# Rebalancing small steps between the Scalar, Vector and Pool engines: attention sink column, next-to-last router score sum, index conversion and first final-norm tile

A Trainium2 kernel in raw Bass, reviewed for correctness before it was run.

## The reference

~~~python
import jax, jax.numpy as jnp
from jax import lax
import numpy as np
D_MODEL = 1024
BATCH = 1
SEQ = 512
DEPTH = 1
N_META = 16
BLOCK = 128
N_PAD = BLOCK - N_META
HG_HEADS = 4
HG_DK = 128
HG_DV = 128
HG_WIDTH = HG_HEADS * HG_DK
AT_QHEADS = 8
AT_KVHEADS = 2
AT_GROUP = AT_QHEADS // AT_KVHEADS
AT_HDIM = 64
AT_WIDTH = AT_QHEADS * AT_HDIM
AT_KV_WIDTH = AT_KVHEADS * AT_HDIM
WINDOW = 128
IN_COLS = 4 * HG_WIDTH + AT_WIDTH + 2 * AT_KV_WIDTH + 2 * D_MODEL
PK_HEADS = 8
N_KEYS = 128
N_EXPERTS = N_KEYS * N_KEYS
D_QUERY = 256
D_HALF = D_QUERY // 2
TOPK = 16
TOK_BLOCK = 256
EPS = 1e-6
kernel_name = "hybrid_hgrn2_swa_sink_peer_block"
def _rmsnorm(x, g):
    xf = x.astype(jnp.float32)
    y = xf * lax.rsqrt(jnp.mean(xf * xf, axis=-1, keepdims=True) + EPS)
    return (y * g.astype(jnp.float32)).astype(x.dtype)
def _hgrn2(q, f_logit, v, lb):
    B, L = q.shape[:2]
    lb = lb.reshape(HG_HEADS, HG_DK).astype(jnp.float32)
    f = lb + (1.0 - lb) * jax.nn.sigmoid(f_logit.astype(jnp.float32))
    logf = jnp.log(f)
    k = 1.0 - f
    pad = ((0, 0), (N_PAD, 0), (0, 0), (0, 0))
    qf = jnp.pad(q.astype(jnp.float32), pad)
    logf = jnp.pad(logf, pad)
    k = jnp.pad(k, pad)
    vf = jnp.pad(v.astype(jnp.float32), pad)
    nc = (L + N_PAD) // BLOCK
    def to_chunks(t):
        return t.reshape(B, nc, BLOCK, HG_HEADS, t.shape[-1]).transpose(1, 0, 3, 2, 4)
    causal = jnp.tril(jnp.ones((BLOCK, BLOCK), dtype=bool))[:, :, None]
    def step(S, inp):
        qc, lc, kc, vc = inp
        A = jnp.cumsum(lc, axis=2)
        diff = A[:, :, :, None, :] - A[:, :, None, :, :]
        decay = jnp.where(causal, jnp.exp(jnp.where(causal, diff, 0.0)), 0.0)
        scores = jnp.einsum('bhtsd,bhsd->bhts', qc[:, :, :, None, :] * decay, kc)
        o = (jnp.einsum('bhts,bhse->bhte', scores, vc)
             + jnp.einsum('bhtd,bhde->bhte', qc * jnp.exp(A), S))
        A_end = A[:, :, -1:, :]
        S = (jnp.exp(A_end[:, :, 0, :])[..., None] * S
             + jnp.einsum('bhsd,bhse->bhde', kc * jnp.exp(A_end - A), vc))
        return S, o
    S0 = jnp.zeros((B, HG_HEADS, HG_DK, HG_DV), jnp.float32)
    _, o = lax.scan(step, S0, (to_chunks(qf), to_chunks(logf), to_chunks(k), to_chunks(vf)))
    o = o.transpose(1, 0, 3, 2, 4).reshape(B, nc * BLOCK, HG_HEADS, HG_DV)
    return o[:, N_PAD:]
def _swa_sinks(q, k, v, sinks):
    B, L = q.shape[:2]
    P = L + N_PAD
    nb = P // BLOCK
    pad = ((0, 0), (N_PAD, 0), (0, 0), (0, 0))
    qb = jnp.pad(q, pad).reshape(B, nb, BLOCK, AT_KVHEADS, AT_GROUP, AT_HDIM)
    kp = jnp.pad(k, pad).reshape(B, nb, BLOCK, AT_KVHEADS, AT_HDIM)
    vp = jnp.pad(v, pad).reshape(B, nb, BLOCK, AT_KVHEADS, AT_HDIM)
    def band(t):
        prev = jnp.pad(t, ((0, 0), (1, 0), (0, 0), (0, 0), (0, 0)))[:, :-1]
        return jnp.concatenate([prev, t], axis=2)
    kb, vb = band(kp), band(vp)
    km, vm = k[:, :N_META], v[:, :N_META]
    scale = AT_HDIM ** -0.5
    s_band = jnp.einsum('bnqhgd,bnshd->bnhgqs', qb, kb).astype(jnp.float32) * scale
    s_meta = jnp.einsum('bnqhgd,bmhd->bnhgqm', qb, km).astype(jnp.float32) * scale
    qpos = jnp.arange(nb * BLOCK).reshape(nb, BLOCK) - N_PAD
    kpos = qpos[:, :1] - BLOCK + jnp.arange(2 * BLOCK)[None, :]
    band_mask = ((kpos[:, None, :] >= N_META)
                 & (kpos[:, None, :] <= qpos[:, :, None])
                 & (qpos[:, :, None] - kpos[:, None, :] < WINDOW))
    meta_mask = jnp.arange(N_META)[None, None, :] <= qpos[:, :, None]
    neg = jnp.finfo(jnp.float32).min
    s_band = jnp.where(band_mask[None, :, None, None], s_band, neg)
    s_meta = jnp.where(meta_mask[None, :, None, None], s_meta, neg)
    s_sink = jnp.broadcast_to(
        sinks.reshape(AT_KVHEADS, AT_GROUP).astype(jnp.float32)[None, None, :, :, None, None],
        s_band.shape[:-1] + (1,))
    p = jax.nn.softmax(jnp.concatenate([s_band, s_meta, s_sink], axis=-1), axis=-1)
    p_band = p[..., :2 * BLOCK].astype(v.dtype)
    p_meta = p[..., 2 * BLOCK:2 * BLOCK + N_META].astype(v.dtype)
    o = (jnp.einsum('bnhgqs,bnshd->bnqhgd', p_band, vb)
         + jnp.einsum('bnhgqm,bmhd->bnqhgd', p_meta, vm))
    return o.reshape(B, P, AT_WIDTH)[:, N_PAD:]
def _peer(h, w_q, subkeys, u, v):
    B, L, D = h.shape
    T = B * L
    Tp = -(-T // TOK_BLOCK) * TOK_BLOCK
    t = jnp.pad(h.reshape(T, D), ((0, Tp - T), (0, 0))).reshape(Tp // TOK_BLOCK, TOK_BLOCK, D)
    def block(xb):
        q = (xb @ w_q).reshape(TOK_BLOCK, PK_HEADS, 2, D_HALF)
        s = jnp.einsum('thcd,hcnd->thcn', q, subkeys).astype(jnp.float32)
        sv, si = lax.top_k(s, TOPK)
        cand = sv[:, :, 0, :, None] + sv[:, :, 1, None, :]
        cand_idx = si[:, :, 0, :, None] * N_KEYS + si[:, :, 1, None, :]
        top_s, pos = lax.top_k(cand.reshape(TOK_BLOCK, PK_HEADS, TOPK * TOPK), TOPK)
        idx = jnp.take_along_axis(cand_idx.reshape(TOK_BLOCK, PK_HEADS, TOPK * TOPK), pos, axis=-1)
        g = jax.nn.softmax(top_s, axis=-1)
        a = jax.nn.gelu(jnp.einsum('td,thkd->thk', xb, u[idx]).astype(jnp.float32), approximate=False)
        w = (g * a).astype(xb.dtype)
        return jnp.einsum('thk,thkd->td', w, v[idx])
    out = lax.map(block, t)
    return out.reshape(Tp, D)[:T].reshape(B, L, D)
def setup_inputs(seed: int = 0) -> dict:
    key = jax.random.key(seed)
    ks = jax.random.split(key, 17)
    f32 = jnp.float32
    nrm = lambda k, shape, s: jax.random.normal(k, shape, f32) * s
    return {
        "x": nrm(ks[0], (BATCH, SEQ, D_MODEL), 1.0),
        "meta_tokens": nrm(ks[1], (N_META, D_MODEL), 1.0),
        "mix_norm_g": 1.0 + nrm(ks[2], (DEPTH, D_MODEL), 0.02),
        "w_in": nrm(ks[3], (DEPTH, D_MODEL, IN_COLS), D_MODEL ** -0.5),
        "b_gate": nrm(ks[4], (DEPTH, 2 * D_MODEL), 0.02),
        "hg_lb_logits": nrm(ks[5], (DEPTH + 1, HG_WIDTH), 0.1),
        "hg_norm_g": 1.0 + nrm(ks[6], (DEPTH, HG_HEADS * HG_DV), 0.02),
        "attn_sinks": nrm(ks[7], (DEPTH, AT_QHEADS), 0.5),
        "w_branch_hg": nrm(ks[8], (DEPTH, HG_HEADS * HG_DV, D_MODEL), (HG_HEADS * HG_DV) ** -0.5),
        "w_branch_attn": nrm(ks[9], (DEPTH, AT_WIDTH, D_MODEL), AT_WIDTH ** -0.5),
        "w_out": nrm(ks[10], (DEPTH, D_MODEL, D_MODEL), D_MODEL ** -0.5),
        "ffn_norm_g": 1.0 + nrm(ks[11], (DEPTH, D_MODEL), 0.02),
        "peer_w_q": nrm(ks[12], (DEPTH, D_MODEL, PK_HEADS * D_QUERY), D_MODEL ** -0.5),
        "peer_subkeys": nrm(ks[13], (DEPTH, PK_HEADS, 2, N_KEYS, D_HALF), D_HALF ** -0.5),
        "peer_u": nrm(ks[14], (DEPTH, N_EXPERTS, D_MODEL), D_MODEL ** -0.5),
        "peer_v": nrm(ks[15], (DEPTH, N_EXPERTS, D_MODEL), 0.5),
        "final_norm_g": 1.0 + nrm(ks[16], (D_MODEL,), 0.02),
    }
def reference(x, meta_tokens, mix_norm_g, w_in, b_gate, hg_lb_logits, hg_norm_g, attn_sinks,
              w_branch_hg, w_branch_attn, w_out, ffn_norm_g, peer_w_q, peer_subkeys,
              peer_u, peer_v, final_norm_g):
    B = x.shape[0]
    h = jnp.concatenate(
        [jnp.broadcast_to(meta_tokens[None].astype(x.dtype), (B, N_META, D_MODEL)), x], axis=1)
    L = h.shape[1]
    lbs = jnp.cumsum(jax.nn.softmax(hg_lb_logits.astype(jnp.float32), axis=0), axis=0)
    sizes = (HG_WIDTH, HG_WIDTH, HG_WIDTH, HG_HEADS * HG_DV, AT_WIDTH, AT_KV_WIDTH, AT_KV_WIDTH, D_MODEL, D_MODEL)
    offsets = [int(o) for o in np.cumsum(sizes)[:-1]]
    for l in range(DEPTH):
        y = _rmsnorm(h, mix_norm_g[l])
        z = y @ w_in[l]
        hq, hf, hi, hgate, aq, ak, av, ga, gb = jnp.split(z, offsets, axis=-1)
        o_hg = _hgrn2(hq.reshape(B, L, HG_HEADS, HG_DK), hf.reshape(B, L, HG_HEADS, HG_DK),
                      hi.reshape(B, L, HG_HEADS, HG_DV), lbs[l])
        o_hg = _rmsnorm(o_hg, hg_norm_g[l].reshape(HG_HEADS, HG_DV)).astype(h.dtype)
        o_hg = o_hg.reshape(B, L, HG_HEADS * HG_DV) * jax.nn.silu(hgate)
        o_at = _swa_sinks(aq.reshape(B, L, AT_QHEADS, AT_HDIM), ak.reshape(B, L, AT_KVHEADS, AT_HDIM),
                          av.reshape(B, L, AT_KVHEADS, AT_HDIM), attn_sinks[l])
        gl = (jnp.concatenate([ga, gb], axis=-1) + b_gate[l]).astype(jnp.float32)
        g_hg = jax.nn.sigmoid(gl[..., :D_MODEL]).astype(h.dtype)
        g_at = jax.nn.sigmoid(gl[..., D_MODEL:]).astype(h.dtype)
        m = g_hg * (o_hg @ w_branch_hg[l]) + g_at * (o_at @ w_branch_attn[l])
        h = h + m @ w_out[l]
        h = h + _peer(_rmsnorm(h, ffn_norm_g[l]), peer_w_q[l], peer_subkeys[l], peer_u[l], peer_v[l])
    return _rmsnorm(h, final_norm_g)[:, N_META:]
_drawn_inputs = setup_inputs
def setup_inputs(seed=0):
    import zlib
    import numpy as np
    out = dict(_drawn_inputs(seed))
    spreads = {}
    factors = {'b_gate': 4.14, 'hg_norm_g': 2.715, 'attn_sinks': 61.629, 'final_norm_g': 8.19}
    for name, (base, spread) in spreads.items():
        noise = np.random.default_rng([zlib.crc32(name.encode()), seed]).standard_normal(out[name].shape)
        drawn = base * np.exp(spread * noise) if base else spread * noise
        out[name] = __import__('jax').numpy.asarray(drawn.astype(out[name].dtype))
    for name, factor in factors.items():
        out[name] = (out[name] * factor).astype(out[name].dtype)
    return out
~~~

## The kernel before

This version passed the check below.

Parts that the change does not touch are left out, as marked.

~~~python
from contextlib import ExitStack
import concourse.bass as bass
from concourse import mybir
F32 = mybir.dt.float32
F32R = mybir.dt.float32r
U32 = mybir.dt.uint32
BF16 = mybir.dt.bfloat16
ALU = mybir.AluOpType
ACT = mybir.ActivationFunctionType
AX_X = mybir.AxisListType.X
P = 128
D = 1024
DC = D // P
TOK = 512
TT = TOK // P
META = 16
LEN = META + TOK
EPS = 1e-6
HH = 4
CH = 32
HALF = CH // 2
NCH = TOK // CH
NBLK = LEN // HALF
TINY = 1e-37
AQ = 8
HD = 64
BAND = 2 * P
KEYS = BAND + META
HIDDEN = -1e30
RH = 8
RS = 2 * RH
NK = 128
TOP = 16
PAIRS = [TOP // (a + 1) for a in range(TOP)]
STARTS = [sum(PAIRS[:a]) for a in range(TOP)]
CAND = sum(PAIRS)
LOWEST = -3.0e38
Z_META = 10
Z_REST = 12
N_Z = Z_META + Z_REST
N_GATE = 16
T_GATE = N_Z
T_BRANCH = T_GATE + N_GATE
T_OUT = T_BRANCH + DC
T_KEYS = T_OUT + DC
T_WQ = T_KEYS + 2
N_TILES = T_WQ + RS
HELD = (5, 6, 7)
DENSE = TOK - P
DTILES = TT - 1
GRP = 4
NGRP = NK // GRP
GT = 32
NPIECE = DENSE // GT
BATCH = 8
PB = GT // BATCH
EXTRA = GT
XP = EXTRA // GT
UCOLS = DENSE - EXTRA
UP = UCOLS // GT
QUAD = P // GT
PIECES = [*range(XP, NPIECE), *range(XP)]
NBATCH = DENSE // BATCH
NMAIN = UCOLS // BATCH
XBATCH = NBATCH - NMAIN
FILL = (5, 5, 6)
GROUP = len(FILL)
U_TOP = 20
LAG = 56
NGROUP = NMAIN // GROUP
U_FILL = 2 * NGROUP + 1
LOOPED = 4
U_AFTER = LAG - U_TOP - U_FILL
NPAIR = NK - LAG
assert NMAIN % GROUP == 2 and U_TOP % 2 == 0 and NPAIR % 2 == 0
SUMS_POS, SUMS_I, SUMS_J = U_TOP - 6, U_TOP - 5, U_TOP - 3
U_BY_POOL = LAG - 4
G_FIRST = 12
ITEMS = 2 * P
SLOTS = 4
ITEMS_FIRST = SLOTS
DOTS = 32
FIN_LOAD = NK - 13
FIN_AT = NK - 4
GATES_TURN = 24
GATES_HG = 24
GATES_MID = 8
GATES_AT = 256
HEADS = TT * AQ // 2
HD_AT = 2
TURNED = 12
SPAN = LEN // 2
XSUM_AT = 4
SQUARES_FIRST = 6
SCAN_AT = 9
WARM = (9, 0, 2, 0)
PER = P // CH
assert GATES_TURN + TT * GATES_HG + GATES_MID + GATES_AT == N_GATE * 3 * DC
EARLY = 2 * P
SPLIT = (("hi", "hi"), ("hi", "lo"), ("lo", "hi"))
# ... lines 101 to 125 left out
def build(nc, xT, x, params, sinks, ffn_g, final_g, wstream, uT, u, v, gates_dram, acc_dram, out):
    ctx = ExitStack()
    with ctx:
        BASE = 16512
        def at(name, shape, dt, offset):
            return nc.alloc_sbuf_tensor_at(name, shape, dt, offset=BASE + offset)
        def sem(name):
            return ctx.enter_context(nc.semaphore(name))
# ... lines 134 to 254 left out
            return t.rearrange("p (c t) -> p c t", t=GT)
        stores = [tokens_in_pieces(act0[:, i]) for i in range(16)] + [tokens_in_pieces(act2[:, i]) for i in range(9)]
        ACC_STORES = range(16, 25)
        ACC_BACK = (NK - 12, NK - 10, NK - 8)
        stores += [tokens_in_pieces(act3[0][:])]
        stores += [act4[:, 0:UP, i * GT:(i + 1) * GT] for i in range((P + EXTRA) // GT)]
        HOLE_STORES = range(26, len(stores))
        stores += [tokens_in_pieces(act1[:, i]) for i in range(19)] + [tokens_in_pieces(act3[1][:])]
        stores += [tokens_in_pieces(act0[:, i]) for i in range(16, 19)]
        stores += [tokens_in_pieces(act3[i][:]) for i in (2, 3)]
        assert len(stores) == LAG
        def stored_act(n):
            return stores[n % LAG]
        ps = ctx.enter_context(nc.psum_tensor("ps", [P, 8, 512], F32))
        vec, poo = sem("vec"), sem("poo")
        names = """g_first avm_ok akx_ok ones_ok par_in sink_in acc_in fin_in consts early_in early_in1 early_hi early_lo xsq_ok xadd_ok xsum_ok sd_ok rstd_ok z_copied gate_copied yhi_ok y_ok w_hi w_lo w_used z_out
            gate_out lb_exp lb_max f_sig og_sig hg_ok tr_mm tr_out_v tr_out_s upd_mm state_ok wsc_mm within_ok
            o_mm o_sum osd_ok on_ok ot_mm gate_sig ohg_f ohg_hi ohg_ok asc_mm amax aexp anorm atr_mm atr_out apv_mm
            oat_hi oat_ok br_f m_hi m_ok acc_mm ffn_in acc_ok ss_ok ysd_ok ynat_ok ht_mm ht_hi ht_ok q_hi q_ok s_mm s_out s_half
            s_used tops_ok topf_ok step_ok cand_ok soft soft_exp gate_ok pos_ok posb_mm isteps_ok jsteps_ok isum_mm jsum_mm ei_ok ej_ok gidx_ok
            ei_mm gate_mm ej_mm lanes_ok ti_ok tj_ok tg_ok hot_ok g_mm g_out
            ynx_in gx_ok wx_gelu wx_ok wx_mm acc_out acc_back u_hi u_lo v_hi v_lo u_mm gelu_ok prod_ok aw_hi aw_ok v_mm o2_mm o2_out item_ok dots_gelu dots_ok
            fss_ok fsd_ok fin_ok stored"""
        S = {n: sem(n) for n in names.split()}
        w_in, g_store, u_in, v_in, gm_in = ([sem(f"{n}{k}") for k in range(2)] for n in ("w_in", "g_store", "u_in", "v_in", "gm_in"))
        row_in = [sem(f"row_in{s}") for s in range(SLOTS)]
        xt_in = [sem(f"xt_in{c}") for c in range(DC)]
        block = ctx.enter_context(nc.Block())
        words = [ps[:, bank, :].bitcast(BF16) for bank in (2, 3)]
        ji_words, hm_words = (words[k][:, 0:2 * DENSE].rearrange("p (a t) -> p a t", a=2) for k in range(2))
        def lo_words(first, last):
# ... lines 286 to 295 left out
        def _(sp):
            sp.dma_start(raw[:, 0, 0:EARLY], wstream[0, :, 0:EARLY]).then_inc(S["early_in"], 16)
            sp.dma_start(xt[:, 0, :], xT[:, 0, :]).then_inc(xt_in[0], 16)
            sp.dma_start(par[:], params).then_inc(S["par_in"], 16)
            sp.dma_start(raw[:, 1, 0:EARLY], wstream[1, :, 0:EARLY]).then_inc(S["early_in1"], 16)
            sp.dma_start(xt[:, 1, :], xT[:, 1, :]).then_inc(xt_in[1], 16)
            sp.dma_start(raw[:, 0, EARLY:D], wstream[0, :, EARLY:D]).then_inc(w_in[0], 16)
            sp.dma_start(xt[:, 2, :], xT[:, 2, :]).then_inc(xt_in[2], 16)
            sp.dma_start(raw[:, 1, EARLY:D], wstream[1, :, EARLY:D]).then_inc(w_in[1], 16)
            for c in range(3, DC):
                sp.dma_start(xt[:, c, :], xT[:, c, :]).then_inc(xt_in[c], 16)
            sp.dma_start(sink[:], sinks.to_broadcast([P, AQ])).then_inc(S["sink_in"], 16)
            with sp.Fori(1, N_TILES // 2, 1) as it:
                for k in range(2):
                    sp.wait_ge(S["w_lo"], it * 2 + (k - 1))
                    sp.dma_start(raw[:, k, :], wstream[bass.ds(it * 2 + k, 1)].rearrange("o p d -> p (o d)")
                                 ).then_inc(w_in[k], 16)
            def load_u(n, block=None):
                sp.dma_start(uraw[:, n % 2, :], uT[n] if block is None else block).then_inc(u_in[n % 2], 16)
            for k in range(2):
                sp.wait_ge(S["w_lo"], N_TILES - 1 + k)
                load_u(k)
            with sp.Fori(1, U_TOP // 2 + 1, 1) as it:
# ... lines 319 to 380 left out
        def _(pool):
# ... lines 382 to 400 left out
            def split_lo(n, k, dst):
                pool.wait_ge(S["w_hi"], n + 1)
                pool.tensor_tensor(dst["lo"], raw[:, k, :], dst["hi"].bitcast(F32), ALU.subtract).then_inc(S["w_lo"], 1)
            def slot(k):
                return {part: w[part][:, k, :] for part in w}
            pool.wait_ge(S["w_lo"], 3)
            def scale_blocks(first, last, dst, shift, copied, ok):
                with pool.Fori(first // 2, last // 2, 1) as it:
# ... lines 409 to 415 left out
            split_lo(4, 0, slot(0))
            pool.wait_ge(S["rstd_ok"], 1)
            for k in range(4):
                if k == 3:
                    split_lo(5, 1, slot(1))
                pool.wait_ge(S["z_copied"], k + 1)
                own = zm[:, k:k + 1, :]
                pool.tensor_tensor(own, own, rstd[:].unsqueeze(1), ALU.mult).then_inc(S["z_out"], 1)
            scale_blocks(4, 8, zr, 4, "z_copied", "z_out")
            scale_blocks(8, 14, zm, 4, "z_copied", "z_out")
            scale_blocks(14, N_Z, zr, 10, "z_copied", "z_out")
            scale_blocks(T_GATE, T_BRANCH, gates, T_GATE, "gate_copied", "gate_out")
            with pool.Fori(T_BRANCH // 2 + 1, (T_OUT + HELD[0] - 1) // 2, 1) as it:
                for k in range(2):
                    split_lo(it * 2 + k, k, slot(k))
            pool.wait_ge(S["w_lo"], T_KEYS)
            for k in range(2):
                split_lo(T_KEYS + k, k, {p: keys[p][:, k * RH:(k + 1) * RH, :].rearrange("p r n -> p (r n)") for p in keys})
            def score_sum(r):
                pool.wait_ge(S["s_half"], r + 1)
                need(pool, S["s_used"], r - 1)
                own = halfscore[:, r % 2]
                pool.tensor_tensor(score[:, r % 2], own[:, :, 0, :], own[:, :, 1, :], ALU.add).then_inc(S["s_out"], 1)
            for n in range(RS):
                split_lo(T_WQ + n, n % 2, slot(n % 2))
                if n >= 3:
                    score_sum(n - 3)
            score_sum(RS - 3)
            def u_split(n):
                pool.wait_ge(S["u_hi"], n + 1)
                pool.tensor_tensor(uw["lo"][:, n % 2, :], uraw[:, n % 2, :], uw["hi"][:, n % 2, :].bitcast(F32),
                                   ALU.subtract).then_inc(S["u_lo"], 1)
            def gather_x(q):
                need(pool, S["item_ok"], q - SLOTS + 1)
                pool.indirect_dma_start(out=rows[q % SLOTS][:], out_offset=None, in_=u,
                                        in_offset=bass.IndirectOffsetOnAxis(ap=gidx_x[:, q:q + 1], axis=0)
                                        ).then_inc(row_in[q % SLOTS], 16)
            u_split(0)
            score_sum(RS - 2)
            u_split(1)
            score_sum(RS - 1)
            for n in range(2, U_TOP + 1):
                if n == U_TOP - 1:
                    pool.wait_ge(S["gx_ok"], 1)
                    gather_x(0)
                    gather_x(1)
                if n == U_TOP:
                    gather_x(2)
                    gather_x(3)
                if n == 10:
                    pool.tensor_copy(lanes[:], iota[:].unsqueeze(2).to_broadcast([P, NK, 2]))
                    pool.tensor_copy(ident_w[:], ident[:]).then_inc(S["lanes_ok"], 1)
                if n == 5:
                    pool.wait_ge(S["topf_ok"], 1)
                    pool.tensor_copy(step_f[:, :, :, 0:1], top_f[:, :, :, 0:1]).then_inc(S["step_ok"], 1)
                if n in (6, 7):
                    own = slice((n - 6) * TT // 2, (n - 5) * TT // 2)
# ... lines 473 to 507 left out
        def _(act):
            def split_hi(n, k, dst=None):
# ... lines 510 to 512 left out
                elif n >= T_WQ:
                    act.wait_ge(S["w_used"], n - 3 if n >= T_WQ + 2 else T_OUT + HELD[0])
                act.activation(w["hi"][:, k, :] if dst is None else dst, raw[:, k, :], ACT.Copy).then_inc(S["w_hi"], 1)
            def spans(ap):
                return ap.rearrange("p (b x) -> p b x", b=2)
            act.wait_ge(poo, 1)
            act.activation(rstd[:, 0:1], eps[:], ACT.Copy)
            act.wait_ge(S["early_in"], 16)
            act.activation(w["hi"][:, 0, 0:EARLY], raw[:, 0, 0:EARLY], ACT.Copy).then_inc(S["early_hi"], 1)
            act.wait_ge(S["par_in"], 16)
            for c in range(DC):
                act.wait_ge(xt_in[c], 16)
# ... lines 525 to 531 left out
            for c in range(DC):
                if c == SQUARES_FIRST:
                    act.wait_ge(S["w_used"], 1)
                    split_hi(2, 0)
                    act.activation(spans(zm[:, 0]), ps[:, 0:2, 0:SPAN], ACT.Copy).then_inc(S["z_copied"], 1)
                act.activation(xsq[:, c, :], xt[:, c, :], ACT.Square).then_inc(S["xsq_ok"], 1)
            act.wait_ge(S["w_used"], 2)
            act.activation(spans(zm[:, 1]), ps[:, 4:6, 0:SPAN], ACT.Copy).then_inc(S["z_copied"], 1)
            split_hi(3, 1)
            act.wait_ge(S["xsum_ok"], 1)
            act.activation(spans(sd[:]), ps[:, 6:8, 0:SPAN], ACT.Sqrt, bias=eps[:], scale=1.0 / D).then_inc(S["sd_ok"], 1)
            act.wait_ge(S["lb_max"], 1)
            act.activation(lbw[:, 3:5], lbw[:, 1:3], ACT.Exp).then_inc(S["lb_exp"], 1)
            def z_pair(it, dst, shift, meta):
                for k in range(2):
                    own = bass.ds(it * 2 + (k - shift), 1)
                    act.wait_ge(S["w_used"], it * 2 + (k + 1))
                    if meta:
                        act.activation(dst[:, own, :].rearrange("p o (b x) -> p (o b) x", b=2), ps[:, 4 * k:4 * k + 2, 0:SPAN], ACT.Copy
                                       ).then_inc(S["z_copied"], 1)
                    else:
                        act.activation(dst[:, own, :], ps[:, 4 * k:4 * k + 1, :], ACT.Copy).then_inc(S["z_copied"], 1)
                    split_hi(it * 2 + (k + 2), k)
            def z_tiles(first, last, dst, shift, meta):
                with act.Fori(first // 2, last // 2, 1) as it:
                    z_pair(it, dst, shift, meta)
            def gate_out(t):
                act.wait_ge(S["w_used"], T_GATE + t + 1)
                act.activation(gates[:, t, :], ps[:, 2 + t % 2, :], ACT.Copy).then_inc(S["gate_copied"], 1)
                split_hi(T_GATE + t + 2, t % 2)
            z_pair(1, zm, 0, True)
            act.wait_ge(S["z_out"], 4)
            act.activation(f_z, f_z, ACT.Sigmoid).then_inc(S["f_sig"], 1)
            z_tiles(4, 8, zr, 4, False)
            z_tiles(8, 14, zm, 4, True)
            z_tiles(14, N_Z, zr, 10, False)
            for n in range(1, TURNED, 2):
                act.wait_ge(S["tr_mm"], n + 1)
                act.activation(transposed_dst(n), transposed_src(n), ACT.Copy).then_inc(S["tr_out_s"], 1)
            for t in gate_blocks_done(0, GATES_TURN):
                gate_out(t)
            act.wait_ge(S["hg_ok"], 1)
            act.wait_ge(S["z_out"], N_Z)
            act.activation(osig[:], og_z, ACT.Sigmoid).then_inc(S["og_sig"], 1)
            for tt in range(TT):
# ... lines 577 to 587 left out
            def exponentials(p):
                lo = P if p < 4 else 0
                act.wait_ge(S["amax"], p + 1)
                need(act, S["atr_mm"], p)
                for s in range(2):
                    act.activation(atp[:, s, lo:KEYS + 1], atsc[:, s, lo:KEYS + 1], ACT.Exp, bias=atstat[:, 0, s:s + 1],
                                   accum_out=atstat[:, 1, s:s + 1]).then_inc(S["aexp"], 1)
            def turned(p):
                lo = P if p < 4 else 0
                act.wait_ge(S["atr_mm"], p + 1)
                need(act, S["apv_mm"], p)
                act.activation(atpT[:, :, lo:BAND], ps[:, 4:6, lo:BAND], ACT.Copy).then_inc(S["atr_out"], 1)
                act.activation(atpTm[:], ps[0:2 * META, 4, BAND:BAND + P], ACT.Copy).then_inc(S["atr_out"], 1)
            def attention_hi(tt):
                act.wait_ge(S["apv_mm"], 4 * (tt + 1))
                act.activation(oat["hi"][:, :, tt * P:(tt + 1) * P],
                               ps[:, tt % 2, :].rearrange("p (c t) -> p c t", c=4), ACT.Copy).then_inc(S["oat_hi"], 1)
            for i in range(HEADS + 1):
                if i >= 5 and i % 4 == 1:
                    attention_hi(i // 4 - 1)
                if i:
                    turned(i - 1)
                if i < HEADS:
                    exponentials(i)
                if i == HEADS:
                    attention_hi(TT - 1)
                for t in gate_blocks_done(gates_before(i), gates_before(i + 1)):
                    gate_out(t)
                if HD_AT <= i < HD_AT + 2 * HH and (i - HD_AT) % 2 == 0:
                    h = (i - HD_AT) // 2
                    act.wait_ge(S["ohg_f"], TT)
                    act.activation(ohg["hi"][:, h, :], o_hg[:, h, :], ACT.Copy).then_inc(S["ohg_hi"], 1)
            def gate_sigmoids(c):
                for t in (c, DC + c):
                    act.wait_ge(S["gate_out"], t + 1)
                    act.activation(gates[:, t, :], gates[:, t, :], ACT.Sigmoid, bias=b_gate[:, t:t + 1]
                                   ).then_inc(S["gate_sig"], 1)
            for c in range(2):
                gate_sigmoids(c)
            act.wait_ge(S["asc_mm"], HEADS)
            act.dma_start(ffn_row[:], ffn_g.to_broadcast([P, D])).then_inc(S["ffn_in"], 16)
            act.dma_start(acc[:], x.rearrange("(t p) d -> p t d", p=P)).then_inc(S["acc_in"], 16)
            for c in range(DC):
                split_hi(T_BRANCH + c + 2, c % 2)
                if c + 2 < DC:
                    gate_sigmoids(c + 2)
                act.wait_ge(S["br_f"], c + 1)
                act.activation(m["hi"][:, c, :], mtmp[:, c % 2, 0, :], ACT.Copy).then_inc(S["m_hi"], 1)
            def split_keys(k):
                split_hi(T_KEYS + k, k, keys["hi"][:, k * RH:(k + 1) * RH, :].rearrange("p r n -> p (r n)"))
# ... lines 638 to 672 left out
            def u_split(n, k):
                act.wait_ge(u_in[k], (n - k) * 8 + 16)
                need(act, S["u_mm"], n - 1)
                act.activation(uw["hi"][:, k, :], uraw[:, k, :], ACT.Copy).then_inc(S["u_hi"], 1)
            for n in range(RS + 1):
                if n == RS:
                    act.wait_ge(S["w_used"], T_KEYS + RS)
                    u_split(1, 1)
                if n < RS:
                    act.wait_ge(S["w_used"], T_KEYS + n + 1)
                    need(act, S["s_mm"], n - 1)
                    act.activation(q2["hi"][:, n % 2, :], ps[:, n % 2, :], ACT.Copy).then_inc(S["q_hi"], 1)
                    if T_WQ + n + 2 < N_TILES:
                        split_hi(T_WQ + n + 2, n % 2)
                if n >= 1:
# ... lines 688 to 690 left out
                    act.activation(halfscore[:, (n - 1) % 2].rearrange("p (b t) a n -> p b (t a n)", b=2), ps[:, bank:bank + 2, :],
                                   ACT.Copy).then_inc(S["s_half"], 1)
                if n == RS - 2:
                    u_split(0, 0)
# ... lines 695 to 703 left out
            def squares(tt):
                act.activation(fin_sq[:], acc[:, tt, :], ACT.Square, accum_out=rowstat[:, 0, tt:tt + 1]).then_inc(S["fss_ok"], 1)
            def spread(tt):
                act.wait_ge(S["fss_ok"], tt + 1)
                act.activation(rowstat[:, 1, tt:tt + 1], rowstat[:, 0, tt:tt + 1], ACT.Sqrt, bias=eps[:],
                               scale=1.0 / D).then_inc(S["fsd_ok"], 1)
            def v_split(m):
                act.wait_ge(v_in[m % 2], m // 2 * 16 + 16)
                need(act, S["v_mm"], m - 1)
                act.activation(vw["hi"][:, m % 2, :], vraw[:, m % 2, :], ACT.Copy).then_inc(S["v_hi"], 1)
            def weight_hi(m):
                act.wait_ge(S["prod_ok"], m + 1)
                need(act, S["v_mm"], m - 1)
                act.activation(act_w["hi"][:, m % 2, :], prod[:, m % 2, :], ACT.Copy).then_inc(S["aw_hi"], 1)
            for n in range(U_TOP):
                if n == 2:
                    act.wait_ge(S["tops_ok"], RS)
                    act.activation(top_f[:], top_i[:], ACT.Copy).then_inc(S["topf_ok"], 1)
                if n == 13:
                    act.wait_ge(S["soft"], 1)
                    act.activation(gate[:], gate[:], ACT.Exp).then_inc(S["soft_exp"], 1)
                if n == SUMS_I:
                    act.wait_ge(S["isum_mm"], 1)
                    act.activation(ei[:], grid(ps[:, 6, :]), ACT.Copy).then_inc(S["ei_ok"], 1)
                    act.activation(tab_ji[:, 1], ps[:, 6, P:TOK].rearrange("p (t k) -> p t k", k=P), ACT.Copy).then_inc(S["ti_ok"], 1)
                    act.wait_ge(S["gate_ok"], 1)
                    act.activation(tab_g[:, 0], gate[:, 1:TT].rearrange("p t h k -> p t (h k)"), ACT.Copy).then_inc(S["tg_ok"], 1)
                if n == SUMS_J:
                    act.wait_ge(S["jsum_mm"], 1)
                    act.activation(ej[:], grid(ps[:, 7, :]), ACT.Copy).then_inc(S["ej_ok"], 1)
                    act.activation(tab_ji[:, 0], ps[:, 7, P:TOK].rearrange("p (t k) -> p t k", k=P), ACT.Copy).then_inc(S["tj_ok"], 1)
                if n < U_TOP - 1:
                    u_split(n + 2, n % 2)
                    gelu(n)
            def gates_out(batch):
                o, s = batch // PB, batch % PB
                c = PIECES[o]
                for q in range(2):
                    act.wait_ge(S["g_mm"], 2 * batch + q + 1)
                    if s == q == 0:
                        need(act, g_store[o % 2], o // 2 * 16)
                    t = s * BATCH + q * 4
                    act.activation(piece[o % 2][:, :, t:t + 4].rearrange("p i t -> p t i"),
                                   ps[:, 4 + batch % 2 * 2 + q, :].rearrange("p (t i) -> p t i", t=4), ACT.Copy
                                   ).then_inc(S["g_out"], 1)
                if s == PB - 1:
                    act.wait_ge(S["g_out"], (o + 1) * 2 * PB)
                    there = gates_dram[:, :, c * GRP * GT:(c + 1) * GRP * GT].rearrange("g j r -> j g r")
                    here = piece[o % 2][:].rearrange("p (g i) t -> p g (i t)", i=GRP)
                    first = 0
                    if o == NPIECE - 1:
                        first = G_FIRST
                        act.dma_start(there[:, 0:first], here[:, 0:first]).then_inc(S["g_first"], 16)
                    act.dma_start(there[:, first:NGRP], here[:, first:NGRP]).then_inc(g_store[o % 2], 16)
            for batch in range(NMAIN):
# ... lines 759 to 807 left out
        def _(dve):
# ... lines 809 to 881 left out
            ins.then_inc(S["hg_ok"], 1)
            dve.wait_ge(S["z_out"], 14)
            chain.done(dve.memset(avm[:], 0.0))
            for s in range(2):
                kv = slice(s * HD, (s + 1) * HD)
                ins = dve.tensor_copy(avm[kv, s * META:(s + 1) * META], av_z[kv, 0:META])
            ins.then_inc(S["avm_ok"], 1)
            for i in range(TT - 1):
                dve.tensor_copy(akx[:, i, 0:BAND], ak_z[:, META + i * P:META + i * P + BAND])
            dve.tensor_copy(akx[:, :, BAND:KEYS], ak_z[:, 0:META].unsqueeze(1).to_broadcast([P, TT - 1, META])
                            ).then_inc(S["akx_ok"], 1)
            for n in range(0, TURNED, 2):
                dve.wait_ge(S["tr_mm"], n + 1)
# ... lines 895 to 929 left out
                        ins = dve.scalar_tensor_tensor(out=state[:, (c + 1) % 4, head], in0=state[:, c % 4, head],
                                                       scalar=ecol[:, h, c:c + 1], in1=ps[:, 4 + c % PER, head],
                                                       op0=ALU.mult, op1=ALU.add)
                    ins.then_inc(S["state_ok"], 1)
                if c == PER - 1:
                    dve.wait_ge(S["og_sig"], 1)
                    for h in range(HH):
                        ins = dve.scalar_tensor_tensor(out=og_z[:, h, :], in0=og_z[:, h, :], scalar=hg_g[:, h:h + 1],
                                                       in1=osig[:, h, :], op0=ALU.mult, op1=ALU.mult)
                    chain.done(ins)
                if c >= PER and c % PER == 1:
                    natural(c // PER - 1)
                if c >= PER and c % PER == 2:
                    gated(c // PER - 1)
            def logits(p):
                lo, c = P if p < 4 else 0, p % 4
                dve.wait_ge(S["asc_mm"], p + 1)
                if p == 0:
                    dve.wait_ge(S["sink_in"], 16)
                need(dve, S["aexp"], 2 * p)
                dve.tensor_copy(atsc[:, :, KEYS:KEYS + 1], sink[:].rearrange("p (s c) -> p s c", s=2)[:, :, c:c + 1])
                chain.done(dve.scalar_tensor_tensor(out=atsc[:, :, lo:KEYS], in0=ps[:, 6:8, lo:KEYS], scalar=HD ** -0.5,
                                                    in1=bandmask[:, lo:KEYS].unsqueeze(1).to_broadcast([P, 2, KEYS - lo]),
                                                    op0=ALU.mult, op1=ALU.add))
                dve.tensor_reduce(atstat[:, 0, :], atsc[:, :, lo:KEYS + 1], AX_X, ALU.max,
                                  negate=True).then_inc(S["amax"], 1)
            def normalise(p):
                lo = P if p < 4 else 0
                dve.wait_ge(S["aexp"], 2 * (p + 1))
                chain.done(dve.reciprocal(atstat[:, 2, :], atstat[:, 1, :]))
                for s in range(2):
                    dve.tensor_scalar(atp[:, s, lo:BAND], atp[:, s, lo:BAND], atstat[:, 2, s:s + 1], None, ALU.mult)
                dve.tensor_tensor(atpm[:], atp[:, :, BAND:KEYS], atstat[:, 2, :].unsqueeze(2).to_broadcast([P, 2, META]),
                                  ALU.mult).then_inc(S["anorm"], 1)
            def attention_lo(tt):
                own = slice(tt * P, (tt + 1) * P)
                dve.wait_ge(S["oat_hi"], tt + 1)
                dve.tensor_tensor(oat["lo"][:, :, own], ps[:, tt % 2, :].rearrange("p (c t) -> p c t", c=4),
                                  oat["hi"][:, :, own].bitcast(F32), ALU.subtract).then_inc(S["oat_ok"], 1)
            dve.wait_ge(S["consts"], 1)
            for i in range(HEADS):
                logits(i)
# ... lines 972 to 984 left out
            for c in range(DC):
                s = c % 2
                dve.wait_ge(S["w_used"], T_BRANCH + c + 1)
                need(dve, S["m_ok"], c - 1)
                dve.wait_ge(S["gate_sig"], 2 * (c + 1))
                dve.tensor_tensor(mtmp[:, s, 0, :], gates[:, c, :], ps[:, 2 * s, :], ALU.mult)
                chain.done(dve.tensor_tensor(mtmp[:, s, 1, :], gates[:, DC + c, :], ps[:, 2 * s + 1, :], ALU.mult))
                dve.tensor_tensor(mtmp[:, s, 0, :], mtmp[:, s, 0, :], mtmp[:, s, 1, :], ALU.add).then_inc(S["br_f"], 1)
                dve.wait_ge(S["m_hi"], c + 1)
                dve.tensor_tensor(m["lo"][:, c, :], mtmp[:, s, 0, :], m["hi"][:, c, :].bitcast(F32),
                                  ALU.subtract).then_inc(S["m_ok"], 1)
            dve.wait_ge(S["w_lo"], T_OUT + HELD[0] - 1)
            for c in range(HELD[0] - 1, DC):
                hi, lo = (held[c][p][:] for p in ("hi", "lo")) if c in HELD else (w[p][:, c % 2, :] for p in ("hi", "lo"))
                dve.wait_ge(S["w_hi"], T_OUT + c + 1)
                dve.tensor_tensor(lo, raw[:, c % 2, :], hi.bitcast(F32), ALU.subtract).then_inc(S["w_lo"], 1)
            dve.wait_ge(S["acc_in"], 16)
            dve.wait_ge(S["ffn_in"], 16)
            def turned_lo(tt):
# ... lines 1004 to 1007 left out
            for tt in range(TT):
                for n in (2 * tt, 2 * tt + 1):
                    if n < 2 * TT - 1:
                        dve.wait_ge(S["acc_mm"], n + 1)
                    else:
                        dve.wait_ge(S["w_used"], T_OUT + DC)
                    own = acc[:, n // 2, n % 2 * 512:(n % 2 + 1) * 512]
                    dve.tensor_tensor(own, own, ps[:, n, :], ALU.add).then_inc(S["acc_ok"], 1)
                dve.wait_ge(S["ysd_ok"], tt + 1)
                chain.done(dve.reciprocal(rowstat[:, 2, tt:tt + 1], rowstat[:, 1, tt:tt + 1]))
                dve.scalar_tensor_tensor(out=ynat[:, tt, :], in0=acc[:, tt, :], scalar=rowstat[:, 2, tt:tt + 1],
                                         in1=ffn_row[:], op0=ALU.mult, op1=ALU.mult).then_inc(S["ynat_ok"], 1)
                if tt:
                    turned_lo(tt - 1)
            turned_lo(TT - 1)
            def set_tops(n):
                s = n % 2
                dve.wait_ge(S["s_out"], n + 1)
                for tt in range(TT):
                    ins = dve.max(top_v[:, tt, n, 0:8], score[:, s, tt, :])
                chain.done(ins)
                for tt in range(TT):
                    dve.max_index(top_i[:, tt, n, 0:8], top_v[:, tt, n, 0:8], score[:, s, tt, :])
                for tt in range(TT):
                    ins = dve.match_replace(scut[:, s, tt, :], top_v[:, tt, n, 0:8], score[:, s, tt, :], LOWEST)
                ins.then_inc(S["s_used"], 1)
                dve.wait_ge(S["s_used"], n + 1)
                for tt in range(TT):
                    ins = dve.max(top_v[:, tt, n, 8:16], scut[:, s, tt, :])
                chain.done(ins)
                for tt in range(TT):
                    ins = dve.max_index(top_i[:, tt, n, 8:16], top_v[:, tt, n, 8:16], scut[:, s, tt, :])
                ins.then_inc(S["tops_ok"], 1)
            for n in range(RS + 1):
                if n < RS:
# ... lines 1043 to 1221 left out
            for vb in range(NK):
# ... lines 1223 to 1226 left out
                for q in range(first, middle):
                    item(q)
                if vb + 2 < NK:
                    v_split(vb + 2)
                    weight_lo(vb + 2)
                if vb + 3 < NK:
                    weigh(vb + 3)
                for q in range(middle, last):
                    item(q)
                if vb - 2 in summed:
                    c = summed.index(vb - 2)
                    own = slice(c * DOTS, (c + 1) * DOTS)
                    dve.wait_ge(S["dots_gelu"], c + 1)
                    dve.tensor_tensor(pick_w[:, own], dots[:, own], flat_tile(gate)[:, own], ALU.mult
                                      ).then_inc(S["dots_ok"], 1)
                if vb == FIN_AT:
                    scaled(0)
            dve.wait_ge(S["acc_back"], 16 * (TT - 1))
            for tt in range(1, TT):
                for j in (2 * tt - 2, 2 * tt - 1):
                    own = acc[:, tt, j % 2 * 512:(j % 2 + 1) * 512]
                    dve.wait_ge(S["o2_mm"], j + 1)
                    dve.tensor_tensor(own, own, ps[:, 2 + j, :], ALU.add).then_inc(S["o2_out"], 1)
                if tt > 1:
                    scaled(tt - 1)
            scaled(TT - 1)
        @block.tensor
        def _(pe):
            def three(dst, lhs, rhs, first, last):
                for i, (a, b) in enumerate(SPLIT):
                    ins = pe.matmul(dst, lhs[a], rhs[b], start=first and i == 0, stop=last and i == 2)
# ... lines 1258 to 1272 left out
            def z_pair(it, meta):
                for k in range(2):
                    pe.wait_ge(S["w_lo"], it * 2 + (k + 1))
                    need(pe, S["z_copied"], it * 2 + (k - 1))
                    if meta:
                        for c in range(DC):
                            ins = with_meta(k, c)
                    else:
                        ins = project(k, y, ps[:, 4 * k, :])
                    ins.then_inc(S["w_used"], 1)
            pe.wait_ge(S["ones_ok"], 1)
            for c in range(DC // 2):
                for _ in range(WARM[c]):
                    pe.matmul(ps[:, 7, 0:P], ones[:], ones[:], start=True, stop=True)
                pe.wait_ge(S["y_ok"], c + 1)
                for k in range(2):
                    if c == 0:
                        pe.wait_ge(S["early_lo"], k + 1)
                    if c * P == EARLY:
                        pe.wait_ge(S["w_lo"], k + 1)
                    with_meta(k, c)
            for k in range(2):
                for c in range(DC // 2, DC):
                    if k == 0:
                        pe.wait_ge(S["y_ok"], c + 1)
                    ins = with_meta(k, c)
                ins.then_inc(S["w_used"], 1)
            pe.wait_ge(S["w_lo"], 3)
            pe.wait_ge(S["z_copied"], 1)
            for c in range(DC):
                if c == XSUM_AT:
                    pe.wait_ge(S["consts"], 1)
                    pe.wait_ge(S["xadd_ok"], DC - 1)
                    for n, own in enumerate(halves):
                        ins = pe.matmul(ps[:, 6 + n, 0:SPAN], ones[:], xsq[:, 0, own], start=True, stop=True)
                    ins.then_inc(S["xsum_ok"], 1)
                ins = with_meta(0, c)
            ins.then_inc(S["w_used"], 1)
# ... lines 1311 to 1666 left out
def kernel(x, meta_tokens, mix_norm_g, w_in, b_gate, hg_lb_logits, hg_norm_g, attn_sinks, w_branch_hg,
# ... lines 1668 to 1709 left out
    ins = [nc.dram_tensor(k, t.shape, F32, kind="ExternalInput").ap() for k, t in arrays.items()]
    gates_dram = nc.dram_tensor("gates_dram", [NGRP, P, NPIECE * GRP * GT], F32, kind="Internal").ap()
    acc_dram = nc.dram_tensor("acc_dram", [P, TT - 1, D], F32, kind="Internal").ap()
    out = nc.dram_tensor("out", (TOK, D), F32, kind="ExternalOutput").ap()
# ... lines 1714 to 1717 left out
~~~

## The change

The change takes short pieces of work off busy or stalled engines. The sink logit column of each attention head pair is now written by the Scalar engine, one pair ahead and guarded by a new semaphore `sink_ok`. The Vector engine adds the two score halves of router step 14 itself, so Pool can run `u_split(1)` sooner. The float copy of the top-k indices moves behind the next `u_split`, and the first final-norm tile moves one value block later, so that neither engine waits early.

~~~diff
--- before.py
+++ after.py
@@ -266,9 +266,9 @@
         def stored_act(n):
             return stores[n % LAG]
         ps = ctx.enter_context(nc.psum_tensor("ps", [P, 8, 512], F32))
         vec, poo = sem("vec"), sem("poo")
-        names = """g_first avm_ok akx_ok ones_ok par_in sink_in acc_in fin_in consts early_in early_in1 early_hi early_lo xsq_ok xadd_ok xsum_ok sd_ok rstd_ok z_copied gate_copied yhi_ok y_ok w_hi w_lo w_used z_out
+        names = """g_first avm_ok akx_ok ones_ok par_in sink_in sink_ok acc_in fin_in consts early_in early_in1 early_hi early_lo xsq_ok xadd_ok xsum_ok sd_ok rstd_ok z_copied gate_copied yhi_ok y_ok w_hi w_lo w_used z_out
             gate_out lb_exp lb_max f_sig og_sig hg_ok tr_mm tr_out_v tr_out_s upd_mm state_ok wsc_mm within_ok
             o_mm o_sum osd_ok on_ok ot_mm gate_sig ohg_f ohg_hi ohg_ok asc_mm amax aexp anorm atr_mm atr_out apv_mm
             oat_hi oat_ok br_f m_hi m_ok acc_mm ffn_in acc_ok ss_ok ysd_ok ynat_ok ht_mm ht_hi ht_ok q_hi q_ok s_mm s_out s_half
             s_used tops_ok topf_ok step_ok cand_ok soft soft_exp gate_ok pos_ok posb_mm isteps_ok jsteps_ok isum_mm jsum_mm ei_ok ej_ok gidx_ok
@@ -450,10 +450,10 @@
                 pool.indirect_dma_start(out=rows[q % SLOTS][:], out_offset=None, in_=u,
                                         in_offset=bass.IndirectOffsetOnAxis(ap=gidx_x[:, q:q + 1], axis=0)
                                         ).then_inc(row_in[q % SLOTS], 16)
             u_split(0)
-            score_sum(RS - 2)
             u_split(1)
+            pool.wait_ge(S["s_out"], RS - 1)
             score_sum(RS - 1)
             for n in range(2, U_TOP + 1):
                 if n == U_TOP - 1:
                     pool.wait_ge(S["gx_ok"], 1)
@@ -601,15 +601,24 @@
             def attention_hi(tt):
                 act.wait_ge(S["apv_mm"], 4 * (tt + 1))
                 act.activation(oat["hi"][:, :, tt * P:(tt + 1) * P],
                                ps[:, tt % 2, :].rearrange("p (c t) -> p c t", c=4), ACT.Copy).then_inc(S["oat_hi"], 1)
+            def sink_column(p):
+                need(act, S["aexp"], 2 * p)
+                act.activation(atsc[:, :, KEYS:KEYS + 1], sink[:].rearrange("p (s c) -> p s c", s=2)[:, :, p % 4:p % 4 + 1],
+                               ACT.Copy).then_inc(S["sink_ok"], 1)
+            act.wait_ge(S["sink_in"], 16)
+            act.wait_ge(S["asc_mm"], 1)
+            sink_column(0)
             for i in range(HEADS + 1):
                 if i >= 5 and i % 4 == 1:
                     attention_hi(i // 4 - 1)
                 if i:
                     turned(i - 1)
                 if i < HEADS:
                     exponentials(i)
+                if i + 1 < HEADS:
+                    sink_column(i + 1)
                 if i == HEADS:
                     attention_hi(TT - 1)
                 for t in gate_blocks_done(gates_before(i), gates_before(i + 1)):
                     gate_out(t)
@@ -715,11 +724,8 @@
                 act.wait_ge(S["prod_ok"], m + 1)
                 need(act, S["v_mm"], m - 1)
                 act.activation(act_w["hi"][:, m % 2, :], prod[:, m % 2, :], ACT.Copy).then_inc(S["aw_hi"], 1)
             for n in range(U_TOP):
-                if n == 2:
-                    act.wait_ge(S["tops_ok"], RS)
-                    act.activation(top_f[:], top_i[:], ACT.Copy).then_inc(S["topf_ok"], 1)
                 if n == 13:
                     act.wait_ge(S["soft"], 1)
                     act.activation(gate[:], gate[:], ACT.Exp).then_inc(S["soft_exp"], 1)
                 if n == SUMS_I:
@@ -733,8 +739,11 @@
                     act.activation(ej[:], grid(ps[:, 7, :]), ACT.Copy).then_inc(S["ej_ok"], 1)
                     act.activation(tab_ji[:, 0], ps[:, 7, P:TOK].rearrange("p (t k) -> p t k", k=P), ACT.Copy).then_inc(S["tj_ok"], 1)
                 if n < U_TOP - 1:
                     u_split(n + 2, n % 2)
+                    if n == 2:
+                        act.wait_ge(S["tops_ok"], RS)
+                        act.activation(top_f[:], top_i[:], ACT.Copy).then_inc(S["topf_ok"], 1)
                     gelu(n)
             def gates_out(batch):
                 o, s = batch // PB, batch % PB
                 c = PIECES[o]
@@ -941,17 +950,15 @@
                     natural(c // PER - 1)
                 if c >= PER and c % PER == 2:
                     gated(c // PER - 1)
             def logits(p):
-                lo, c = P if p < 4 else 0, p % 4
+                lo = P if p < 4 else 0
                 dve.wait_ge(S["asc_mm"], p + 1)
-                if p == 0:
-                    dve.wait_ge(S["sink_in"], 16)
                 need(dve, S["aexp"], 2 * p)
-                dve.tensor_copy(atsc[:, :, KEYS:KEYS + 1], sink[:].rearrange("p (s c) -> p s c", s=2)[:, :, c:c + 1])
                 chain.done(dve.scalar_tensor_tensor(out=atsc[:, :, lo:KEYS], in0=ps[:, 6:8, lo:KEYS], scalar=HD ** -0.5,
                                                     in1=bandmask[:, lo:KEYS].unsqueeze(1).to_broadcast([P, 2, KEYS - lo]),
                                                     op0=ALU.mult, op1=ALU.add))
+                dve.wait_ge(S["sink_ok"], p + 1)
                 dve.tensor_reduce(atstat[:, 0, :], atsc[:, :, lo:KEYS + 1], AX_X, ALU.max,
                                   negate=True).then_inc(S["amax"], 1)
             def normalise(p):
                 lo = P if p < 4 else 0
@@ -1021,8 +1028,12 @@
                     turned_lo(tt - 1)
             turned_lo(TT - 1)
             def set_tops(n):
                 s = n % 2
+                if n == RS - 2:
+                    dve.wait_ge(S["s_half"], n + 1)
+                    dve.tensor_tensor(score[:, s], halfscore[:, s, :, 0, :], halfscore[:, s, :, 1, :], ALU.add
+                                      ).then_inc(S["s_out"], 1)
                 dve.wait_ge(S["s_out"], n + 1)
                 for tt in range(TT):
                     ins = dve.max(top_v[:, tt, n, 0:8], score[:, s, tt, :])
                 chain.done(ins)
@@ -1238,9 +1249,9 @@
                     own = slice(c * DOTS, (c + 1) * DOTS)
                     dve.wait_ge(S["dots_gelu"], c + 1)
                     dve.tensor_tensor(pick_w[:, own], dots[:, own], flat_tile(gate)[:, own], ALU.mult
                                       ).then_inc(S["dots_ok"], 1)
-                if vb == FIN_AT:
+                if vb == NK - 3:
                     scaled(0)
             dve.wait_ge(S["acc_back"], 16 * (TT - 1))
             for tt in range(1, TT):
                 for j in (2 * tt - 2, 2 * tt - 1):
~~~

## The check

The check is the build for the chip, then a run in the instruction-level simulator with its race detector on. The run must end, and the outputs must be finite and agree with the reference within bounds. The ways it can end:

A. it passes
B. a data race: two accesses to the same memory (SBUF, PSUM or DRAM) that nothing orders, a PSUM bank conflict among them
C. a semaphore race: a wait that different increments can meet, or an increment or clear that is not ordered with a wait and can change what the wait sees
D. deadlock or hang: instructions wait on each other for ever, whether the build finds the cycle, the simulator stops, or the run times out
E. NaN or inf turns up in an output or on the way
F. wrong values: finite, but they differ from the reference by more than the check allows
G. a read of memory that was never written or still holds another tile's data, or an access out of bounds
H. the build refuses the kernel: no space, an operand or instruction that the hardware rules do not allow, or a check of the builder such as low-precision accumulation
I. the chip stops the program with an error

## The review, before the run

**Sink column in `atsc` (new writer: ACT).**
- Writer against the previous pair's readers: `sink_column(p)` runs `need(act, S["aexp"], 2 * p)`, so both Exp reads of pair p-1 have completed. The DVE `tensor_reduce` of p-1 is ordered before those reads, because `exponentials` waits `amax`.
- Writer against this pair's readers: DVE waits `S["sink_ok"], p + 1` directly before the reduce. `exponentials(p)` waits `amax` p+1, which follows that wait, so ACT's read of its own column is ordered through DVE.
- DVE's masked logits write `lo:KEYS` while ACT writes `KEYS:KEYS+1`. The elements are disjoint, although the ACT column of s=0 lies between the two DVE runs.
- Counts: one call before the loop plus `if i + 1 < HEADS` gives 16 increments. Waits run from 1 to 16. The column index `p % 4` is unchanged.
- Cycle check: `sink_column(i+1)` stands right after `exponentials(i)` and before `turned(i)`. It depends only on ACT's own Exp increments. `logits(i+1)` already needed `aexp` 2(i+1), so no new cycle appears.
- The initial `asc_mm` wait is weaker than the old chain through `amax`, so it cannot newly block. `sink_in` is now waited on the engine that reads `sink`.
- Doubtful: SBUF is placed by hand, and the layout is not shown. DVE's first write to `atsc` came after its own wait for `asc_mm`. ACT's first write is ordered only by ACT's own history and `asc_mm >= 1`. If `atsc` overlaid scratch used by the last `natural` or `gated` step on DVE, this would race. PE must free banks 6 and 7 before the first score matmul, which covers most of the recurrence. This place deserves the least trust.

**Score sum 14 on DVE.**
- Pool supplies sums 0 to 13, which is 14 increments of `s_out`. `set_tops(13)` on DVE waits 14, so DVE's own increment is strictly the 15th. Pool's added `pool.wait_ge(S["s_out"], RS - 1)` makes sum 15 the 16th. No wait can be met by the wrong increment. `w_lo` already uses the same Pool/DVE hand-over.
- Input: `S["s_half"], n + 1` is 15, exactly ACT's write of half-score 14.
- Output: score slot 0 was last read by `set_tops(12)`. DVE waited `s_used` 13 there after `match_replace`, so the overwrite is safe.
- Read after write: DVE waits `s_out` 15 on its own add. The Trainium skill's VectorE page says same-engine order alone is not enough, and this wait supplies what is needed.
- Pool's `u_split(1)` no longer stands behind sum 14. The visible `w_used` waits suggest `uw` reuses weight slots, not half-scores. Later Pool work still follows the `s_out` wait.
- Slices match the old ones: `halfscore[:, s, :, 0, :]` equals `own[:, :, 0, :]`, and all three operands have shape [128, 4, 128].
- No cycle: `set_tops(14)` already depended on `s_half` 15 through Pool.

**`top_f` after `u_split(4)`.**
- `u_split(4)` needs `u_mm` 3, hence Pool's `u_split(2)` and `gelu(0)`. Pool reaches that after sum 15 and does not wait `topf_ok` until n == 5. ACT can therefore always reach the `tops_ok` wait.
- `topf_ok` is still incremented once and still precedes `gelu(2)`.

**`scaled(0)` at vb 125.**
- By then `v_split(127)` and `weight_lo(127)` are already issued, so PE keeps its inputs even if DVE waits for `fsd_ok`. Moving later keeps every earlier dependence. A consumer of `fin_ok` could deadlock only if it stood in front of the last value loads or splits; those lines are not shown, but that is unlikely.

**Builder and numerics.** The names and lists come to roughly 150 semaphores, below the 256 of the hardware. The moved sum is the same fp32 add, and the sink copy is an exact-purpose Copy. Every sink column and score slot is written before it is read.

Chances: A 0.76, B 0.11, C 0.03, D 0.05, E 0.005, F 0.02, G 0.01, H 0.01, I 0.005.
Forecast: A

## The result

The version passed the check. It also gave the right result on a Trainium2 chip.

## An earlier try

An earlier version of this change failed with a data race:

~~~text
RaceCondition: Single-core race (core 0)
WRITE(atsc_87) without proper synchronization with prior op READ(atsc_87) which is Activation instruction #107, but this WRITE is only synchronized with Activation instructions through #106.
Prior Instruction I-2700 : ACT Activation wait:S[amax]>=1 out=[dt.float32@atp_88_set+128:[[560, 128], [1, 145]], dt.float32@atstat_59_set+2:[[6, 128], [1, 1]]] in=[dt.float32@atsc_87_set+128:[[560, 128], [1, 145]], dt.float32@atstat_59_set:[[6, 128], [1, 1]], 1, 0] func=ActivationFunctionType.Exp  update:S[aexp]++1
Current Instruction I-2702 : ACT Activation out=[dt.float32@atsc_87_set+272:[[560, 128], [280, 2]]] in=[dt.float32@sink_55_set+1:[[8, 128], [4, 2]], 0, 1, 0] func=ActivationFunctionType.Copy  update:S[sink_ok]++1
~~~

From that version to this one:

~~~diff
--- before.py
+++ after.py
@@ -597,18 +597,19 @@
                 act.wait_ge(S["atr_mm"], p + 1)
                 need(act, S["apv_mm"], p)
                 act.activation(atpT[:, :, lo:BAND], ps[:, 4:6, lo:BAND], ACT.Copy).then_inc(S["atr_out"], 1)
                 act.activation(atpTm[:], ps[0:2 * META, 4, BAND:BAND + P], ACT.Copy).then_inc(S["atr_out"], 1)
             def attention_hi(tt):
                 act.wait_ge(S["apv_mm"], 4 * (tt + 1))
                 act.activation(oat["hi"][:, :, tt * P:(tt + 1) * P],
                                ps[:, tt % 2, :].rearrange("p (c t) -> p c t", c=4), ACT.Copy).then_inc(S["oat_hi"], 1)
             def sink_column(p):
+                need(act, S["aexp"], 2 * p)
                 act.activation(atsc[:, :, KEYS:KEYS + 1], sink[:].rearrange("p (s c) -> p s c", s=2)[:, :, p % 4:p % 4 + 1],
                                ACT.Copy).then_inc(S["sink_ok"], 1)
             act.wait_ge(S["sink_in"], 16)
             act.wait_ge(S["asc_mm"], 1)
             sink_column(0)
             for i in range(HEADS + 1):
                 if i >= 5 and i % 4 == 1:
                     attention_hi(i // 4 - 1)
                 if i:
~~~

## Which parts matter

Each of these was run through the same check:

- the change without its part at lines 612 to 721 (from `if i == HEADS:`) of the kernel before: deadlocked ("DeadlockException: Deadlock detected! / simulate(): machine quiescent with 27 timeline(s) still parked — deadlock: /   core 0 I-1064: parked on SemWait { wait: SyncWait { sync_type: semaphore, id: 125, ant_name: Some("w_hi"), wait_mode: sem_ge_reg, wait_value: None, wait_reg: Some("Pool_tmp_1061") }, receive_overhead_ns: 35 }")
- the change without its part at lines 737 to 737 (from `gelu(n)`) of the kernel before: deadlocked ("DeadlockException: Deadlock detected! / simulate(): machine quiescent with 29 timeline(s) still parked — deadlock: /   core 0 I-11251: parked on SemWait { wait: SyncWait { sync_type: semaphore, id: 212, ant_name: Some("u_lo"), wait_mode: sem_ge_imm, wait_value: Some(6), wait_reg: None }, receive_overhead_ns: 12 }")

## Why

The version passed with the race detector on and was right on a Trainium2 chip. The earlier try and the two runs with a part left out decide two places. The rest is reading of the code.

**Sink column against the previous pair's Exp.** ACT writes `atsc[:, :, KEYS:KEYS + 1]` for pair i+1 right after `exponentials(i)`, which reads `lo:KEYS + 1` of both halves. Without a wait this is a write after a read on one engine.

The earlier try lacked the wait and failed there. Its prior read waits `S[amax]>=1`, so it is pair 0's Exp. It covers elements 128 to 272 of a row. The racing write starts at element 272 and reads `sink` at offset 1, so it is `sink_column(1)`.

The tool counted ACT as synchronised only through #106, so ACT's own program order did not count. `need(act, S["aexp"], 2 * p)` closes it: for p = 1 it waits for two increments, which are both Exp reads of pair 0.

**Sink column against DVE.** `dve.wait_ge(S["sink_ok"], p + 1)` stands before the reduce that reads column `KEYS`. DVE's reduce of pair p-1 is ordered before the new write, because `exponentials(p-1)` waited on `amax`. One call before the loop and 15 inside give 16 increments for waits 1 to 16.

**With the part at lines 612 to 721 left out,** the call `sink_column(i + 1)` is gone and the old `top_f` block stays.
- On DVE, `logits(1)` reaches its wait for `sink_ok` 2 before the reduce that would raise `amax` to 2.
- On ACT, `sink_column(0)` comes before the loop, and no later call remains. ACT cannot pass `exponentials(1)`, which needs `amax` 2.
- So DVE waits for an increment that nobody issues, ACT waits for DVE, and Pool's looped `split_lo` waits for ACT's later splits. The printed Pool wait on `w_hi` agrees; the tool names only one of 27 parked timelines.

**With the part at line 737 left out,** the `top_f` copy is deleted but not put back.
- On Pool, `pool.wait_ge(S["topf_ok"], 1)` stands at n == 5. By then `u_split` 0 to 4 have raised `u_lo` to 5.
- On ACT no increment of `topf_ok` remains. Pool waits for ever, and the printed waiter for `u_lo` 6 waits for Pool's `u_split(5)`.

This shows that deletion and insertion belong together. It says nothing about which position is better.

**Score sum 14.** Pool makes sums 0 to 13, so `s_out` is 14. DVE's add is increment 15. `pool.wait_ge(S["s_out"], RS - 1)` holds Pool's sum 15 back to be increment 16. Without that line, Pool's sum 15 waits only for `s_half` 16 and `s_used` 14, so its increment could meet DVE's wait for 15 before DVE's add is complete (not run). DVE reads its own sum only after `dve.wait_ge(S["s_out"], n + 1)`. Slot 0 of `score` was last read in `set_tops(12)`, where DVE already waited for `s_used` 13.

**`scaled(0)`.** At vb 125, `v_split(127)` and `weight_lo(127)` stand earlier in DVE's order, so after the move from 124 the step holds neither of these back from PE.

**Not settled.** No run removes the score-sum part, the `scaled(0)` part or the `asc_mm` wait before `sink_column(0)`. The hand-made placement of `atsc` is not printed; the clean race detector and the right results speak for it, not a reading. No timing is shown.

## On a chip

Here the chip run closes the question for one result: the version was right on a Trainium2 chip. In general a simulator pass leaves real timing open. The Trainium skill's VectorE page reports stale same-engine reads on trn2 where no semaphore stands between two consecutive VectorE operations, and here the waits on `s_out` and `sink_ok` rest on code, not on timing.

## The review in hindsight

The forecast was right. The deciding step was the first one: "`sink_column(p)` runs `need(act, S["aexp"], 2 * p)`, so both Exp reads of pair p-1 have completed." The earlier try failed with exactly that line missing. The count of `s_out`, with DVE's increment strictly the 15th, was also worked out rather than assumed.

The place given the least trust, the first ACT write to a hand-placed `atsc`, turned out clean. The lines that would close it by reading are left out.

The count of semaphores was right, but the margin it implied was not. The review set "roughly 150 semaphores, below the 256 of the hardware" against the limit as if numbering began at zero. The tool messages give `w_hi` id 125 and `u_lo` id 212. The 87 steps between them match the list of names exactly, so `g_first` has id 102. If the numbering goes on without gaps, the last `xt_in` has id 251. The new `sink_ok` fitted, but with far less room than the review implied. These ids appear only in the run messages, so the review could not have read them from the code.

## What to carry to other kernels

When a write moves onto the engine that also reads the buffer, look for a semaphore wait on that engine's own earlier reads; the race detector did not accept program order in its place. When two engines share one counting semaphore and different increments could meet a wait on it, give each increment a fixed number, and hold the later engine back until the earlier one has counted. When an instruction moves, check that its increment is still issued and that its place does not stand behind a waiter that needs it: two half-applied edits here ended in deadlock.
